# A change to a kernel

A Trainium2 kernel in Tile. Each change is traced through the code before it is run; then its result is given, and at the end why.

## The inputs

From the reference program:

~~~python
D_MODEL = 1024
BATCH = 1
SEQ = 1024
DEPTH = 1
N_META = 16
BLOCK = 128
N_PAD = BLOCK - N_META
SB_HEADS = 8
SB_HEAD_DIM = 64
SB_WIDTH = SB_HEADS * SB_HEAD_DIM
SSM_HEADS = 16
SSM_HEAD_DIM = 64
SSM_WIDTH = SSM_HEADS * SSM_HEAD_DIM
SSM_GROUPS = 2
SSM_STATE = 128
CONV_K = 4
CONV_CH = SSM_WIDTH + 2 * SSM_GROUPS * SSM_STATE
MLA_HEADS = 8
Q_LORA = 384
KV_LORA = 256
QK_NOPE = 64
QK_ROPE = 32
V_HEAD = 64
MLA_WIDTH = MLA_HEADS * V_HEAD
ROPE_BASE = 10000.0
MIX_WIDTH = SB_WIDTH + SSM_WIDTH + MLA_WIDTH
D_FF = -(-8 * D_MODEL // (3 * 256)) * 256
IN_SPLITS = (SB_WIDTH, SB_WIDTH, SB_WIDTH, SSM_WIDTH, CONV_CH, SSM_HEADS, Q_LORA, KV_LORA, QK_ROPE)
IN_DIM = 3 * SB_WIDTH + SSM_WIDTH + CONV_CH + SSM_HEADS + Q_LORA + KV_LORA + QK_ROPE
EPS = 1e-6
kernel_name = "hymba_sb_ssd_mla_hybrid"
F32 = jnp.float32
_drawn_inputs = setup_inputs
def setup_inputs(seed: int = 0) -> dict:
    key = jax.random.key(seed)
    ks = jax.random.split(key, 24)
    def dense(k, shape, fan_in):
        return jax.random.normal(k, shape, F32) * fan_in ** -0.5
    def gain(k, shape):
        return 1.0 + 0.02 * jax.random.normal(k, shape, F32)
    dt0 = jnp.exp(jax.random.uniform(ks[6], (DEPTH, SSM_HEADS), F32, math.log(1e-3), math.log(1e-1)))
    return {
        "x": jax.random.normal(ks[0], (BATCH, SEQ, D_MODEL), F32),
        "meta_tokens": jax.random.normal(ks[1], (N_META, D_MODEL), F32),
        "mix_norm_g": gain(ks[2], (DEPTH, D_MODEL)),
        "w_in": dense(ks[3], (DEPTH, D_MODEL, IN_DIM), D_MODEL),
        "conv_w": dense(ks[4], (DEPTH, CONV_K, CONV_CH), CONV_K),
        "conv_b": 0.02 * jax.random.normal(ks[5], (DEPTH, CONV_CH), F32),
        "dt_bias": dt0 + jnp.log(-jnp.expm1(-dt0)),
        "a_log": jnp.log(jax.random.uniform(ks[7], (DEPTH, SSM_HEADS), F32, 1.0, 16.0)),
        "d_skip": gain(ks[8], (DEPTH, SSM_HEADS)),
        "ssm_norm_g": gain(ks[9], (DEPTH, SSM_WIDTH)),
        "q_norm_g": gain(ks[10], (DEPTH, Q_LORA)),
        "w_uq": dense(ks[11], (DEPTH, Q_LORA, MLA_HEADS * (QK_NOPE + QK_ROPE)), Q_LORA),
        "kv_norm_g": gain(ks[12], (DEPTH, KV_LORA)),
        "w_ukv": dense(ks[13], (DEPTH, KV_LORA, MLA_HEADS * (QK_NOPE + V_HEAD)), KV_LORA),
        "w_out": dense(ks[14], (DEPTH, MIX_WIDTH, D_MODEL), MIX_WIDTH),
        "ffn_norm_g": gain(ks[15], (DEPTH, D_MODEL)),
        "w_gate": dense(ks[16], (DEPTH, D_MODEL, D_FF), D_MODEL),
        "w_up": dense(ks[17], (DEPTH, D_MODEL, D_FF), D_MODEL),
        "w_down": dense(ks[18], (DEPTH, D_FF, D_MODEL), D_FF),
        "final_norm_g": gain(ks[19], (D_MODEL,)),
    }
def setup_inputs(seed=0):
    import zlib
    import numpy as np
    out = dict(_drawn_inputs(seed))
    spreads = {}
    factors = {'mix_norm_g': 2.806,
     'conv_b': 3.101,
     'd_skip': 64.0,
     'ssm_norm_g': 15.896,
     'q_norm_g': 8.0,
     'kv_norm_g': 8.0,
     'ffn_norm_g': 4.675,
     'final_norm_g': 8.068}
    for name, (base, spread) in spreads.items():
        noise = np.random.default_rng([zlib.crc32(name.encode()), seed]).standard_normal(out[name].shape)
        drawn = base * np.exp(spread * noise) if base else spread * noise
        out[name] = __import__('jax').numpy.asarray(drawn.astype(out[name].dtype))
    for name, factor in factors.items():
        out[name] = (out[name] * factor).astype(out[name].dtype)
    return out
~~~

## The kernel

This version passes the check below. Parts that the changes do not touch are left out, as marked.

~~~python
import math
from contextlib import ExitStack
import numpy as np
import concourse.bass as bass
import concourse.tile as tile
from concourse import mybir
from concourse.masks import make_identity
from concourse._compat import with_exitstack
F32 = mybir.dt.float32
F32R = mybir.dt.float32r
BF16 = mybir.dt.bfloat16
AF = mybir.ActivationFunctionType
ALU = mybir.AluOpType
AX = mybir.AxisListType
PSUM = bass.MemoryType.PSUM
DRAM = bass.MemoryType.DRAM
D = 1024
KT = D // 128
SEQ = 1024
META = 16
T = SEQ + META
NQ = SEQ // 128
SB_HEADS = 8
MLA_HEADS = 8
SSM_HEADS = 16
CONV_CH = 1536
NCONV = CONV_CH // 128
Q_LORA = 384
KV_LORA = 256
D_FF = 2816
NF = D_FF // 128
NPLAIN = 2
EPS = 1e-6
NEG = -1e30
# ... lines 35 to 40 stand in the diff
    if n <= 512:
        return [(0, n)]
    blocks = i + 1
    if n <= 1024 and blocks <= 7:
        first = (blocks + 1) // 2 if blocks < 7 else 3
        a = 16 + 128 * first
        return [(0, a), (a, n - a)]
    a = 16 + 128 * 2
    return [(0, a), (a, 384), (a + 384, 384)]
@with_exitstack
def tile_hybrid_block(ctx: ExitStack, tc: tile.TileContext, a: dict):
    nc = tc.nc
    act, dve, pool, pe, sp = nc.scalar, nc.vector, nc.gpsimd, nc.tensor, nc.sync
    PE, DVE, ACT, SP = (getattr(mybir.EngineType, e) for e in ("PE", "DVE", "Activation", "SP"))
    def last_on(engine):
        return next(i for i in reversed(nc.cur_bb.bb.instructions) if i.engine == engine)
    def f32(ap):
        return ap.bitcast(F32)
    dram = ctx.enter_context(tc.tile_pool(name="dram", bufs=1, space=DRAM))
    const = ctx.enter_context(tc.tile_pool(name="const", bufs=1))
    wa = ctx.enter_context(tc.tile_pool(name="wa", bufs=2))
    s_vsb = dram.tile([T + 1, 512], F32, name="s_vsb")
    s_osbh = dram.tile([4, 128, SEQ], F32, name="s_osbh")
    s_osbl = dram.tile([4, 128, SEQ], F32, name="s_osbl")
    s_omla = dram.tile([4, 128, SEQ], F32, name="s_omla")
    s_ossm = dram.tile([8, 128, SEQ], F32, name="s_ossm")
    s_h = dram.tile([8, 128, SEQ], F32, name="s_h")
    s_hops = dram.tile([NF // 2, 8, 128, 512], F32, name="s_hops")
    s_w2 = dram.tile([NF // 2, 128, 512], F32, name="s_w2")
    s_hid = dram.tile([2 * NPLAIN, 128, SEQ], F32, name="s_hid")
    s_y = dram.tile([8, 128, SEQ], F32, name="s_y")
    s_xs = dram.tile([NCONV, 128, T], F32, name="s_xs")
    s_ckv = dram.tile([2, 128, T], F32, name="s_ckv")
    s_cq = dram.tile([3, 128, SEQ], F32, name="s_cq")
    s_kr = dram.tile([64, T], F32, name="s_kr")
    s_krot = dram.tile([32, T], F32, name="s_krot")
    s_kn = dram.tile([4, 128, T], F32, name="s_kn")
    s_qn = dram.tile([4, 128, SEQ], F32, name="s_qn")
    s_qr = dram.tile([2, 128, SEQ], F32, name="s_qr")
# ... lines 80 to 85 stand in the diff
    act.copy(identr, scratch[:, 0:128])
    ident = f32(identr)
    ones = const.tile([128, 128], F32, name="ones")
    dve.memset(ones, 1.0)
    halfcol = const.tile([128, 1], F32, name="halfcol")
    dve.memset(halfcol, 0.5)
    mhalf = const.tile([128, 9], F32, name="mhalf")
    dve.memset(mhalf, -0.5)
    sb_mask = const.tile([128, T], F32, name="sb_mask")
    mla_mask = const.tile([128, 512], F32, name="mla_mask")
    for m, base, fill in ((sb_mask, -1, 1.0), (mla_mask, 0, NEG)):
        pool.memset(m, 0.0)
        last = m[:, m.shape[1] - 128 :]
        pool.affine_select(
            out=last, in_=last, pattern=[[-1, 128]], compare_op=ALU.is_ge, fill=fill,
            base=base, channel_multiplier=1,
        )
    gmix = const.tile([128, KT], F32, name="gmix")
    sp.dma_start(gmix, a["gmix"])
    def load_w(src, cols=1024, wp=None, make=None):
        wp = wp or wa
        raw = wp.tile([128, 1024], F32, tag="wraw", bufs=1, name="wraw")
        sp.dma_start(raw[:, :cols], src)
        hi = make("whi") if make else wp.tile([128, 1024], F32R, tag="whi", name="whi")
        act.copy(hi[:, :cols], raw[:, :cols])
        lo = make("wlo") if make else wp.tile([128, 1024], F32R, tag="wlo", name="wlo")
        pool.tensor_tensor(lo[:, :cols], raw[:, :cols], f32(hi[:, :cols]), op=ALU.subtract)
        return hi, lo
    def dense_fm(dpool, w, nkt, m, mov, chunks, evac):
        hi, lo = w
        for c0, n in chunks:
            ps = dpool.tile([128, 512], F32, tag="d", name="d_ps")
            for kt in range(nkt):
                mh, ml = mov(kt, c0, n)
                wh = hi[:, kt * m : (kt + 1) * m]
                wl = lo[:, kt * m : (kt + 1) * m]
                pe.matmul(ps[:m, :n], wh, mh, start=(kt == 0), stop=False)
                pe.matmul(ps[:m, :n], wl, mh, start=False, stop=False)
                pe.matmul(ps[:m, :n], wh, ml, start=False, stop=(kt == nkt - 1))
            with tc.high_priority(offset=1000):
                evac(ps, c0, n)
    def token_rstd(cols, ps, squares, blocks, width, bufs=1):
        for e, (t0, w) in enumerate(blocks):
            for i, sq in enumerate(squares):
# ... lines 130 to 133 left out
        r = cols.tile([128, nb], F32, tag=f"rc{nb}", bufs=bufs, name="rc")
        e0 = 0
        if blocks[0][1] < 128:
            w = blocks[0][1]
            dve.memset(r[:, 0:1], 1.0)
            dve.tensor_scalar(r[:w, 0:1], ps[:w, 0:1], 1.0 / width, EPS, ALU.mult, ALU.add)
            e0 = 1
        dve.tensor_scalar(r[:, e0:nb], ps[:, e0:nb], 1.0 / width, EPS, ALU.mult, ALU.add)
        pool.tensor_tensor(r, r, mhalf[:, :nb], op=ALU.pow)
        return r
    def spread(row, r, blocks, t0):
        for e, (b0, w) in enumerate(blocks):
# ... lines 146 to 148 left out
    dpool = ctx.enter_context(tc.tile_pool(name="dpsum", bufs=2, space=PSUM))
    tp_st = ExitStack()
    tp = tp_st.enter_context(tc.tile_pool(name="tp", bufs=2, space=PSUM))
    def bank():
        return dpool.tile([128, 512], F32, tag="d", name="d_ps")
    hn_stack = ExitStack()
    ctx_sb = ExitStack()
    keep = hn_stack.enter_context(tc.tile_pool(name="keep", bufs=1))
# ... lines 157 to 159 left out
    fl = hn_stack.enter_context(tc.tile_pool(name="fl", bufs=2))
    def fill_tile(tag, name):
        return fl.tile([128, 388 if tag == "craw" else 384], F32, tag=tag, name=name)
    hnp = hn_stack.enter_context(tc.tile_pool(name="hnp", bufs=1))
# ... lines 164 to 166 left out
    p0 = p0_st.enter_context(tc.tile_pool(name="p0", bufs=1))
    ps0 = p0_st.enter_context(tc.tile_pool(name="ps0", bufs=1, space=PSUM))
    sbq = ctx_sb.enter_context(tc.tile_pool(name="sbq", bufs=4, side="right", reuse_waits="tile"))
    sbv = ctx_sb.enter_context(tc.tile_pool(name="sbv", bufs=2, side="right", reuse_waits="tile"))
    xT = p0.tile([128, KT, T], F32, name="xT")
    raws = [sbq.tile([128, 1024], F32, tag=tag, name="raw") for tag in ("KS", "KS", "K", "K")]
    sqs = [sbq.tile([128, 1024], F32, tag="Q", name="sqs") for _ in range(2)]
    def value_tile(name):
        return sbv.tile([128, 2304], F32R, tag="V", name=name)
    def load_x(i, pairs=range(0, KT, 2)):
        c = slice(CH_ALL[i][0], sum(CH_ALL[i]))
        for k in pairs:
            sp.dma_start(xT[:, k : k + 2, c], a["xT"][k : k + 2, :, c].rearrange("k p t -> p k t"))
    def first_weight(raw, src, hi, lo, engines, first_hi=None):
        m = 1024 // len(engines)
        for j, eng in enumerate(engines):
            c = slice(m * j, m * (j + 1))
            sp.dma_start(raw[:, c], src[:, c])
            if first_hi is dve and j == 0:
                dve.tensor_copy(hi[:, c], raw[:, c])
            else:
                act.copy(hi[:, c], raw[:, c])
            eng.tensor_tensor(lo[:, c], raw[:, c], f32(hi[:, c]), op=ALU.subtract)
        return hi, lo
    def first_operands(i):
        c = slice(CH_ALL[i][0], sum(CH_ALL[i]))
        for k in range(KT):
            g = gmix[:, k : k + 1]
            act.activation(HH[k][:, c], xT[:, k, c], AF.Identity, scale=g)
            dve.scalar_tensor_tensor(HL[k][:, c], xT[:, k, c], g, f32(HH[k][:, c]), ALU.mult, ALU.subtract)
    def chunk_squares(i):
        c0, n = CH_ALL[i]
# ... lines 199 to 204 left out
        for k in range(KT):
            x = xT[:, k, c0 : c0 + n]
            act.activation(squares[k], x, AF.Square)
            if k > 0:
                dve.tensor_tensor(acc, acc, squares[k], op=ALU.add)
        return acc
    def chunk_rstd(i, acc):
# ... lines 212 to 214 left out
        with tc.high_priority(offset=200):
# ... lines 216 to 219 left out
            act.copy(row[:, :n], rrow[:, :n])
        return r, row
    def normalise(i, row):
        c0, n = CH_ALL[i]
        c = slice(c0, c0 + n)
        for k in range(KT):
            hn = xT[:, k, c]
            dve.scalar_tensor_tensor(hn, hn, gmix[:, k : k + 1], row[:, :n], ALU.mult, ALU.mult)
            act.copy(HH[k][:, c], hn)
            (pool if k % 2 else dve).tensor_tensor(HL[k][:, c], hn, f32(HH[k][:, c]), op=ALU.subtract)
# ... lines 230 to 233 left out
    def hn_mov(kt, c0, n):
        return HH[kt][:, c0 : c0 + n], HL[kt][:, c0 : c0 + n]
    def hn_real(kt, c0, n):
        return HH[kt][:, META + c0 : META + c0 + n], HL[kt][:, META + c0 : META + c0 + n]
    def meta_tiles(work):
        tiles = [work.tile([128, 256], F32R, tag=f"pm{e}", bufs=1, name="pm") for e in range(2)]
# ... lines 240 to 242 left out
    def weighted_values(tp, pvp, work, j, rows, V, hh, dram_out, pm, base=None):
# ... lines 244 to 252 left out
        def split(pt, n):
            nb = 4 if work is not sbb else 2
            ph = work.tile([128, 512], F32R, tag="ph", bufs=nb, name="ph")
            pl = work.tile([128, 512], F32R, tag="pl", bufs=nb, name="pl")
            act.copy(ph[:, :n], pt[:, :n])
            dve.tensor_tensor(pl[:, :n], pt[:, :n], f32(ph[:, :n]), op=ALU.subtract)
            return ph, pl
        pt = tp.tile([128, 512], F32, tag="tp", name="ptm")
        pe.transpose(pt[:META, 0:128], pe_odd[:, 0:META], ident)
# ... lines 262 to 265 left out
        for g in range(j + 1):
            last = g == j
            pt = tp.tile([128, 512], F32, tag="tp", name="ptg")
            for e in range(2):
                k0 = META + 128 * (2 * g + e)
# ... lines 271 to 277 left out
        half = work.tile([64, 256], F32, tag="half", bufs=1, name="half")
# ... lines 279 to 315 left out
    def load_values(work, src, p, stage):
        cols = slice(128 * p, 128 * (p + 1))
        V = values_tile(work)
        for b0, parts in value_parts():
            raw = stage.tile([128, 5, 2, 64], F32, tag="vst", bufs=1, name="vst")
            for rows, bs in parts:
                dst = slice(b0 + bs.start, b0 + bs.stop)
# ... lines 323 to 327 left out
    def load_value_steps(work, stage, p):
        cols = slice(128 * p, 128 * (p + 1))
        V = values_tile(work)
        last = work.tile([128, 2, NQ], F32, tag="vlast", name="vlast")
        for half in (slice(0, 64), slice(64, 128)):
            for h in range(2):
                c0 = 128 * p + 64 * h
                src = s_vsb[META + 128 :: 128, c0 : c0 + 64].rearrange("b d -> d b")
                sp.dma_start(last[half, h], src)
        for b0, parts in value_parts():
            raw = stage.tile([128, 5, 2, 64], F32, tag="vst", bufs=1, name="vst")
            prev = stage.tile([128, 5, 2, 64], F32, tag="vsp", bufs=1, name="vsp")
            for rows, bs in parts:
                t0, _ = BLOCKS[b0 + bs.start]
                nb, n = bs.stop - bs.start, rows.stop - rows.start
                for dst, r0 in ((raw, 1 + t0), (prev, t0)):
                    src = s_vsb[r0 : r0 + nb * n, cols].rearrange("(b p) (h d) -> p b h d", p=n, h=2)
# ... lines 345 to 373 left out
        act.activation(d1, d1, AF.Exp, scale=-1.0)
# ... lines 375 to 389 left out
    def running_sums(d1):
# ... lines 391 to 403 left out
        for i, (t0, n) in enumerate(CH_ALL):
# ... lines 405 to 411 left out
            src = acs[:, n - 128 * nb : n].rearrange("h (b t) -> h b t", b=nb)
            sp.dma_start(s_sum[3 * i + 3 - nb : 3 * i + 3].rearrange("b h t -> h b t"), src)
    def conv_unit(u):
        lead = 4
        def evac(ps, t0, m):
# ... lines 417 to 422 left out
            for k in range(3):
                back = 3 - k
                skip = max(0, back - (c0 - t0))
# ... lines 426 to 510 left out
        def k_evac(ps, c0, n, row=None):
# ... lines 512 to 518 left out
        def q_evac(ps, c0, n, row=None):
# ... lines 520 to 527 left out
        return [wa.tile([128, 1024], F32R, tag=tag, name=name) for tag in ("whi", "wlo")]
# ... lines 529 to 533 left out
    first = chunk_squares(0)
# ... lines 535 to 553 left out
        c0, n = CH_ALL[i]
# ... lines 555 to 582 left out
    with ctx_sb as st:
        sbb = st.enter_context(tc.tile_pool(name="sbb", bufs=2, side="right", reuse_waits="tile"))
        sc = st.enter_context(tc.tile_pool(name="sc1", bufs=3, space=PSUM, reuse_waits="tile"))
        pvp = st.enter_context(tc.tile_pool(name="pv1", bufs=1, space=PSUM, reuse_waits="tile"))
# ... lines 587 to 624 left out
    def spread_row(row, r, blocks, chunks, scale=1.0):
        for c0, m in chunks:
# ... lines 627 to 632 left out
    ga = ctx.enter_context(tc.tile_pool(name="ga", bufs=1, side="right", reuse_waits="tile"))
    grow = ga.tile([128, T], F32, name="grow")
    with ExitStack() as st:
        la = st.enter_context(tc.tile_pool(name="la", bufs=1, side="right", reuse_waits="tile"))
        p2_st = ExitStack()
        p2 = p2_st.enter_context(tc.tile_pool(name="p2", bufs=2, side="right", reuse_waits="tile"))
        yps = st.enter_context(tc.tile_pool(name="yps", bufs=4, space=PSUM, reuse_waits="tile"))
# ... lines 640 to 644 left out
        def ssd_chunk(c):
# ... lines 646 to 651 left out
            X = p2.tile([128, D], F32, tag="X", name="X")
# ... lines 653 to 668 left out
            for g in range(2):
# ... lines 670 to 673 left out
                L = p2.tile([128, 8, 128], F32, tag="L", name="L")
# ... lines 675 to 688 left out
                if c > 0:
# ... lines 690 to 696 left out
                    def place(h):
                        return yd[64 * (h % 2) : 64 * (h % 2) + 64, 128 * (h // 2) : 128 * (h // 2 + 1)]
                if c < 8:
# ... lines 700 to 704 left out
                    else:
# ... lines 706 to 708 left out
                        dve.tensor_tensor(S[g], S[g], sps, op=ALU.add)
                if c > 0:
                    for h0 in range(0, 8, 2):
                        for h in (h0, h0 + 1):
                            pe.matmul(place(h), old[:, 64 * h : 64 * (h + 1)], ea[:, h, :], start=True, stop=False)
                        for h in (h0, h0 + 1):
                            hh = 8 * g + h
                            pe.matmul(place(h), X[:, hh * 64 : (hh + 1) * 64], L[:, h, :], start=False, stop=True)
                    for j in range(4):
                        x = xs[:, 4 * g + j]
                        dve.scalar_tensor_tensor(
                            x, x, dsk[:, 4 * g + j : 4 * g + j + 1], yd[:, 128 * j : 128 * (j + 1)], ALU.mult, ALU.add
# ... lines 721 to 734 left out
        def latent(src, nt, n, gain, r, blocks, chunks, scale=1.0):
            H, L = [], []
            for u in range(nt):
                raw = row_tile("lraw")
                sp.dma_start(raw[:, :n], src[u])
                hi = la.tile([128, T], F32R, tag="lat", bufs=6, name="lhi")
                lo = la.tile([128, T], F32R, tag="lat", bufs=6, name="llo")
                act.activation(hi[:, :n], raw[:, :n], AF.Copy, scale=gain[:, u : u + 1])
                dve.scalar_tensor_tensor(
                    lo[:, :n], raw[:, :n], gain[:, u : u + 1], f32(hi[:, :n]), ALU.mult, ALU.subtract
                )
                H.append(hi)
                L.append(lo)
            row = la.tile([128, T], F32, tag="lrow", bufs=1, name="lrow")
            spread_row(row, r, blocks, chunks, scale)
            return (lambda kt, c0, m: (H[kt][:, c0 : c0 + m], L[kt][:, c0 : c0 + m])), row
        def scaled_unit(w, nkt, mov, chunks, n, row, dst):
# ... lines 752 to 755 left out
            sp.dma_start(dst, t[:, :n])
# ... lines 757 to 761 left out
        dve.tensor_tensor(kx[0:32], kx[0:32], ky[0:32], op=ALU.add)
        sp.dma_start(s_krot, kx[0:32])
        ck_mov, ck_row = latent(s_ckv, 2, T, gkv, ck_r, BLOCKS, CH_ALL)
        wv = load_w(a["w_v"])
        for b, (t0, w) in enumerate(BLOCKS):
            ps = bank()
            for kt in range(2):
                ch, cl = ck_mov(kt, t0, w)
                ws = slice(512 * kt, 512 * kt + 512)
                pe.matmul(ps[:w], ch, wv[0][:, ws], start=(kt == 0), stop=False)
                pe.matmul(ps[:w], cl, wv[0][:, ws], start=False, stop=False)
                pe.matmul(ps[:w], ch, wv[1][:, ws], start=False, stop=(kt == 1))
            t = row_tile("vtok")
            act.activation(t[:w, :512], ps[:w], AF.Copy, scale=ck_r[:w, b : b + 1])
            act.dma_start(s_v[b, :w], t[:w, :512])
        wk = load_w(a["w_ukv"])
        for p in range(4):
            scaled_unit([x[:, 256 * p : 256 * (p + 1)] for x in wk], 2, ck_mov, CH_ALL, T, ck_row, s_kn[p])
        cq_mov, cq_row = latent(s_cq, 3, SEQ, gq, cq_r, real, CH_REAL, 1.0 / math.sqrt(96.0))
        ct, sn = row_tile("ct"), row_tile("sn")
        sp.dma_start(ct[:, :SEQ], a["q_cos"])
        sp.dma_start(sn[:, :SEQ], a["q_sin"])
        for t in (ct, sn):
            pool.tensor_tensor(t[:, :SEQ], t[:, :SEQ], cq_row[:, :SEQ], op=ALU.mult)
        for p in range(4):
            if p % 2 == 0:
                wq = load_w(a["w_uq"][p // 2], 768)
            scaled_unit([x[:, 384 * (p % 2) : 384 * (p % 2 + 1)] for x in wq], 3, cq_mov, CH_REAL, SEQ, cq_row, s_qn[p])
        wq = load_w(a["w_uq"][2], 768)
        w1, w2 = ([x[:, 384 * e : 384 * (e + 1)] for x in wq] for e in range(2))
        rot = [row_tile("rot") for _ in range(2)]
        for c0, n in CH_SHORT:
            c = slice(c0, c0 + n)
            banks = []
            dense_fm(dpool, w1, 3, 128, cq_mov, [(c0, n)], lambda ps, *_: banks.append(ps))
            dense_fm(dpool, w2, 3, 128, cq_mov, [(c0, n)], lambda ps, *_: banks.append(ps))
            for half, (op, ta, tb) in enumerate(((ALU.subtract, ct, sn), (ALU.add, sn, ct))):
                t = fill_tile("cacc", "rope")
                dve.tensor_tensor(rot[half][:, c], banks[0][:, :n], ta[:, c], op=ALU.mult)
                dve.tensor_tensor(t[:, :n], banks[1][:, :n], tb[:, c], op=ALU.mult)
                dve.tensor_tensor(rot[half][:, c], rot[half][:, c], t[:, :n], op=op)
        for half in range(2):
            sp.dma_start(s_qr[half], rot[half][:, :SEQ])
    def h_tile(name, dt=F32):
        return hp.tile([128, SEQ], dt, tag="h", name=name)
    def hid_tile(name, dt=F32R):
        return hid.tile([128, SEQ], dt, tag="hid", name=name)
    def h_tile(name, dt=F32):
        return hp.tile([128, SEQ], dt, tag="h", name=name)
    with ExitStack() as st:
        ml = st.enter_context(tc.tile_pool(name="ml", bufs=2, side="right", reuse_waits="tile"))
        mr = st.enter_context(tc.tile_pool(name="mr", bufs=2, side="right", reuse_waits="tile"))
        sc = st.enter_context(tc.tile_pool(name="sc4", bufs=3, space=PSUM, reuse_waits="tile"))
        pvp = st.enter_context(tc.tile_pool(name="pv4", bufs=1, space=PSUM, reuse_waits="tile"))
        def mla_load(h):
            p, hr = h // 2, slice(64 * (h % 2), 64 * (h % 2) + 64)
            out = []
            for cols, parts in (
                (SEQ, [(s_qn[p, hr], 0, 64), (s_qr[0, 16 * h : 16 * h + 16], 64, 80), (s_qr[1, 16 * h : 16 * h + 16], 80, 96)]),
                (T, [(s_kn[p, hr], 0, 64), (s_krot, 64, 96)]),
            ):
                raw = ml.tile([128, T], F32, tag="st", name="st")
                for src, r0, r1 in parts:
                    sp.dma_start(raw[r0:r1, :cols], src)
                hi = ml.tile([128, T], F32R, tag=f"hi{cols}", name="mhi")
                lo = ml.tile([128, T], F32R, tag=f"lo{cols}", name="mlo")
                for c in (slice(0, 512), slice(512, cols)):
                    act.copy(hi[:96, c], raw[:96, c])
                    pool.tensor_tensor(lo[:96, c], raw[:96, c], f32(hi[:96, c]), op=ALU.subtract)
                out += [hi, lo]
            return out
        def mla_row(proj, i, total):
            QH, QL, KH, KL = proj
            n_all = META + 128 * (i + 1)
# ... lines 836 to 841 left out
            banks = []
            for x, (c0, n) in enumerate(chunks):
# ... lines 844 to 848 left out
                if last:
                    dve.tensor_tensor_reduce(
                        ps[:, :n], ps[:, :n], mla_mask[:, 512 - n :], -1.0, sm[:, 0:1] if nch == 2 else -NEG,
                        ALU.add, ALU.min, sm[:, x : x + 1],
                    )
                else:
                    dve.tensor_reduce(sm[:, x : x + 1], ps[:, :n], AX.X, ALU.max, negate=True)
                banks.append((ps, c0, n))
            bias = sm[:, nch - 1 : nch]
            if nch > 2:
                bias = sm[:, 3:4]
                dve.tensor_reduce(bias, sm[:, 0:nch], AX.X, ALU.min)
            for x, (ps, c0, n) in enumerate(banks):
                acc = total if nch == 1 else sm[:, 4 + x : 5 + x]
                sign = -1.0 if x == nch - 1 else 1.0
                act.activation(pr[:, c0 : c0 + n], ps[:, :n], AF.Exp, scale=sign, bias=bias, accum_out=acc)
            if nch > 1:
                dve.tensor_reduce(total, sm[:, 4 : 4 + nch], AX.X, ALU.add)
            return pr
        def mla_head(c):
            nonlocal V
            p, h = c // 2, c % 2
            if h == 0:
                V = load_values(mr, s_v, p, ml)
            proj = mla_load(c)
            inv = mr.tile([128, NQ], F32, tag="inv", bufs=2, name="inv")
            for j in range(NQ // 2):
                rows = [mla_row(proj, i, inv[:, i : i + 1]) for i in (2 * j, 2 * j + 1)]
                weighted_values(tp, pvp, mr, j, rows, V, h, s_omla[p, 64 * h : 64 * (h + 1)], pms[j % 2])
                if j == 1 and c == MLA_HEADS - 1:
                    inverse_sums(c, inv, 0, NQ // 2)
            inverse_sums(c, inv, NQ // 2 if c == MLA_HEADS - 1 else 0, NQ)
        def inverse_sums(c, inv, i0, i1):
            n = i1 - i0
            pt = tp.tile([128, 512], F32, tag="tp", name="invt")
            pe.transpose(pt[:n, 0:128], inv[:, i0:i1], ident)
# ... lines 885 to 894 stand in the diff
        h_st = ExitStack()
        hp = h_st.enter_context(tc.tile_pool(name="hp", bufs=8, reuse_waits="tile"))
        gssm = ga.tile([128, KT], F32, name="gssm")
# ... lines 898 to 927 stand in the diff
            for f in range(KT):
                if f % nf == 0:
                    w = load_w(weights[f // nf])
# ... lines 931 to 939 stand in the diff
    def ffn_bank():
        return pp.tile([128, 512], F32, tag="b", name="b_ps")
    def split(hi, lo, value, eng):
        act.copy(hi, value)
        eng.tensor_tensor(lo, value, f32(hi), op=ALU.subtract)
    def sub(out, x, y):
        dve.tensor_tensor(out, x, y, op=ALU.subtract)
    def add(out, x, y, eng=None):
        (eng or dve).tensor_tensor(out, x, y, op=ALU.add)
    UH, UL = {}, {}
    cols = ctx.enter_context(tc.tile_pool(name="cols", bufs=1, side="right", reuse_waits="tile"))
    gffn = cols.tile([128, KT], F32, name="gffn")
    sp.dma_start(gffn, a["ffn_g"])
    gfin = cols.tile([128, KT], F32, name="gfin")
    sp.dma_start(gfin, a["fin_g"])
    hid = ctx.enter_context(tc.tile_pool(name="hid", bufs=9, side="right", reuse_waits="tile"))
    hic = ctx.enter_context(tc.tile_pool(name="hic", bufs=1, side="right", reuse_waits="tile"))
    hib = ctx.enter_context(tc.tile_pool(name="hib", bufs=2, side="right", reuse_waits="tile"))
    tq = ctx.enter_context(tc.tile_pool(name="tq", bufs=10, side="right", reuse_waits="tile"))
    ub_st = ExitStack()
    ub = ub_st.enter_context(tc.tile_pool(name="ub", bufs=5, side="right", reuse_waits="tile"))
    ue = ub_st.enter_context(tc.tile_pool(name="ue", bufs=2, side="right", reuse_waits="tile"))
    uc = ub_st.enter_context(tc.tile_pool(name="uc", bufs=1, side="right", reuse_waits="tile"))
    def q_tile(name):
        return tq.tile([128, 512], F32, tag="q", name=name)
    def row_sums(squares):
        blocks = [(128 * b, 128) for b in range(4)]
        r = token_rstd(cols, bank(), squares, blocks, D, bufs=2)
        return r, blocks
    def row_spread(r, blocks):
        ps = bank()
        spread(ps, r, blocks, 0)
        return ps
    def normed(k, c):
        u = hT[k][:, HALF[c]]
# ... lines 975 to 977 left out
    def hid_tile(name, dt=F32R):
        nonlocal nhid
        pl, bufs = {1: (hic, 1), 2: (hib, 2), 3: (hib, 2)}.get(nhid % 12, (hid, 9))
        nhid += 1
        return pl.tile([128, SEQ], dt, tag="hid", bufs=bufs, name=name)
    def raw_tile(pl, src=None, dt=F32):
        t = pl.tile([128, 1024], dt, tag="raw", bufs={"ub": 5, "ue": 2, "uc": 1}.get(pl.name, 8), name="raw")
        if src is not None:
            sp.dma_start(t, src)
        return t
    def banks4():
        return [ffn_bank(), ffn_bank(), ffn_bank(), bank()]
    def gather(banks, o0, s):
        for o in range(4):
            add(hT[o0 + o][:, s], hT[o0 + o][:, s], banks[o])
    def operand():
        t = hid_tile("op")
        return t[:, HALF[0]], t[:, HALF[1]]
    def u_late(nm, i, value, eng, make):
        t = make(nm, F32R)
        split(t[:, HALF[0]], t[:, HALF[1]], value, eng)
        UH.setdefault(nm, []).append(t[:, HALF[0]])
        UL.setdefault(nm, []).append(t[:, HALF[1]])
    t = [hid_tile("rows") for _ in range(6)]
    rows, inv = [], grow[:, :SEQ]
    homes = [(raw_tile(ue, dt=F32R), raw_tile(ue, dt=F32R)), (t[0], t[1]), (t[4], t[5]), (t[2], t[3])]
    for kt in range(4):
        hi, lo = homes[kt]
        raw = xr_raw() if kt < 3 else None
        for s in HALF if kt == 3 else (slice(0, SEQ),):
            x = raw if kt < 3 else q_tile("rraw")
            sp.dma_start(x, s_omla[kt, :, s])
            for half in range(2):
                sp.dma_start(inv[64 * half : 64 * half + 64, s], s_inv[2 * kt + half, s].partition_broadcast(64))
            eng = pool if kt < 3 else dve
            eng.tensor_tensor(x, x, inv[:, s], op=ALU.mult)
            split(hi[:, s], lo[:, s], x, eng)
        rows.append((hi, lo))
    xr_st.close()
    ws = [load_w(a["w_o1"][3][g], make=hid_tile if g % 2 else None) for g in range(4)]
    loaded = last_on(SP)
    f1_st = ExitStack()
    f1a = f1_st.enter_context(tc.tile_pool(name="f1a", bufs=1, reuse_waits="tile"))
    f1x = f1_st.enter_context(tc.tile_pool(name="f1x", bufs=6, reuse_waits="tile"))
    def f1_tile(pl, tag, bufs, cols=512, dt=F32):
        return pl.tile([128, cols], dt, tag=tag, bufs=bufs, name=tag)
    def load_first(src):
        hi, lo = load_w(src[0])
        return {i + 1: (hi[:, s], lo[:, s]) for i, s in enumerate(HALF)}
    class GateUp:
# ... lines 1028 to 1031 left out
        def load_early(self):
            for src in (a["w_gate"], a["w_up"]):
                raw = wa.tile([128, 1024], F32, tag="wraw", bufs=1, name="wraw")
                sp.dma_start(raw, src[2 * self.p])
                w = {}
                for i in (1, 2):
                    w[i] = f1_tile(f1x, "wh", 6, dt=F32R), f1_tile(f1x, "wl", 6, dt=F32R)
                    split(*w[i], raw[:, HALF[i - 1]], pool)
                self.w.append(w)
        def load(self, first=True):
            for j, src in enumerate((a["w_gate"], a["w_up"])):
                raw = [f1_tile(f1a, "raw", 4, 1024) for _ in range(2)]
                for e in range(2):
                    sp.dma_start(raw[e], src[2 * self.p + e])
                self.raw.append([raw[i][:, s] for i in range(2) for s in HALF])
                if not first:
                    self.w.append({})
                if len(self.w) == 2 or not first:
                    continue
                hi = wa.tile([128, 1024], F32R, tag="whi", name="whi")
                lo = wa.tile([128, 1024], F32R, tag="wlo", name="wlo")
                split(hi, lo, raw[0], pool)
                self.w.append({1: (hi[:, HALF[0]], lo[:, HALF[0]]), 2: (hi[:, HALF[1]], lo[:, HALF[1]])})
        def sums(self):
            if self.p == 0:
                self.s2 = [q_tile("s2") for _ in range(2)]
            else:
                both = wa.tile([128, 1024], F32, tag="wraw", bufs=1, name="s2")
                self.s2 = [both[:, s] for s in HALF]
            for s2, (a11, a12, a21, a22) in zip(self.s2, self.raw):
                sub(a21, a11, a21)
                sub(s2, a22, a21)
                add(a11, s2, a11)
                sub(a12, a12, s2)
        def split_sums(self, which=(6, 5, 7, 3, 4)):
            for i in which:
                for j in range(2):
                    a11, a12, a21, a22 = self.raw[j]
                    hi, lo = f1_tile(f1x, "wh", 6, dt=F32R), f1_tile(f1x, "wl", 6, dt=F32R)
                    split(hi, lo, {6: self.s2[j], 5: a11, 7: a21, 3: a12, 4: a22}[i], (dve, pool)[i in (6, 7, 4) or self.p == 0 and i == 5])
                    self.w[j][i] = hi, lo
        def product(self, i, u, bank, start, stop, part=slice(0, 8)):
            if i in self.before:
                self.before.pop(i)()
            banks, skip = bank, not start
            for j, k in [(j, k) for j in range(2) for k in range(4)][part]:
                hi, lo = self.w[j][i]
                ks = slice(128 * k, 128 * (k + 1))
                pe.matmul(banks[j], hi[:, ks], UH[u][k], start=start and k == 0, stop=False, skip_group_check=skip)
                pe.matmul(banks[j], lo[:, ks], UH[u][k], start=False, stop=False, skip_group_check=skip)
                pe.matmul(banks[j], hi[:, ks], UL[u][k], start=False, stop=stop and k == 3, skip_group_check=skip)
# ... lines 1083 to 1094 left out
        def hid_sums(self, q):
# ... lines 1096 to 1100 left out
            if q == 1:
                into(h[1], h[3], h[1], ALU.subtract)
                self.store(7, h[1])
                into(h[0], h[1], h[0], ALU.add)
                self.store(6, h[0])
                into(h[3], h[3], h[0], ALU.subtract)
                self.store(5, h[3])
            if q == 2:
                into(h[2], h[2], h[0], ALU.subtract)
# ... lines 1110 to 1113 left out
        def top_first(self):
            A = self.A = [ffn_bank() for _ in range(2)]
# ... lines 1116 to 1120 left out
        def top_second(self, part=slice(0, 8)):
# ... lines 1122 to 1150 left out
    NP = NF // 2
# ... lines 1152 to 1157 left out
    def last_rows(f, c):
        ps = (bank, ffn_bank)[c]()
        wh, wl = (x[:, 512 * (f % 2) : 512 * (f % 2 + 1)] for x in ws[f // 2])
        s = HALF[c]
        for kt, (hi, lo) in enumerate(rows):
            ks = slice(128 * kt, 128 * (kt + 1))
# ... lines 1164 to 1166 left out
        with tc.high_priority(offset=1000):
# ... lines 1168 to 1184 left out
    with tc.high_priority(offset=400):
# ... lines 1186 to 1191 left out
    for nm, u, k0 in (("B11", u11, 0), ("B21", u21, 4)):
# ... lines 1193 to 1204 left out
    with tc.high_priority(offset=100):
# ... lines 1206 to 1213 left out
        for w, src in zip(unit.w, (a["w_gate"], a["w_up"])):
            w.update(load_first(src))
    unit.top_first()
    with tc.high_priority(offset=400):
# ... lines 1218 to 1229 left out
    with tc.high_priority(offset=1000):
# ... lines 1231 to 1257 left out
    unit.before = {3: before3, 7: before7, 4: before4}
    unit.rest()
    for p in range(1, NP):
# ... lines 1261 to 1266 left out
        if p == NP - 1:
            ub_st.close()
            fr = ctx.enter_context(tc.tile_pool(name="fr", bufs=1, side="right", reuse_waits="tile"))
# ... lines 1270 to 1272 left out
    fo = ctx.enter_context(tc.tile_pool(name="fo", bufs=1, reuse_waits="tile"))
    f2 = ctx.enter_context(tc.tile_pool(name="f2", bufs=1, reuse_waits="tile"))
# ... lines 1275 to 1280 left out
    def operand():
        nonlocal nop
        t = fo.tile([128, 1024], F32R, tag="op", bufs=4, name="op") if nop % 16 >= 12 else hid_tile("op")
        nop += 1
        return t
    hT = [f2.tile([128, SEQ], F32, name=f"hF{k}") for k in range(KT)]
    both = wa.tile([128, 1024], F32, tag="wraw", bufs=1, name="E1")
    E1 = [t[:, s] for t in (grow, both) for s in HALF]
    pending = []
    def operands(i, p):
        raw = next_raw()
        left = raw[:, HALF[0]]
        a11, a21, a12, a22 = (a["w_down"][2 * p + e][:, s] for e in range(2) for s in HALF)
# ... lines 1294 to 1311 left out
            hi, lo = (wa.tile([128, 1024], F32R, tag=f"w{x}", name=f"w{x}") for x in ("hi", "lo"))
# ... lines 1313 to 1318 left out
    def product(i, banks, start):
        for p in range(NPLAIN, NP):
            hi, lo = operands(i, p)
            hh, hl = hi[:, HALF[1]], lo[:, HALF[1]]
            for o in range(4):
                os = slice(128 * o, 128 * (o + 1))
                first, last = start and p == NPLAIN, p == NP - 1
# ... lines 1326 to 1328 left out
    lo, hi = HALF
# ... lines 1330 to 1354 left out
    for f in range(2 * NPLAIN):
        parts = []
        for src in (a["w_down"][f], s_hid[f]):
# ... lines 1358 to 1363 left out
    def down(o, t0, n):
# ... lines 1365 to 1367 left out
        ps = ffn_bank()[:, :n]
        for e, (w, h) in enumerate(last):
            wh, wl = (x[:, os] for x in w[o // 4])
# ... lines 1371 to 1401 left out
        with tc.high_priority(offset=1000):
# ... lines 1403 to 1412 left out
        with tc.high_priority(offset=100):
# ... lines 1414 to 1421 left out
                t = f2.tile([128, 1024], F32, tag="raw", bufs=8, name="outt")[:, : ng * n].rearrange("p (o t) -> p o t", o=ng)
# ... lines 1423 to 1429 left out
    rstds = wa.tile([128, 1024], F32, tag="wraw", bufs=1, name="rstds")
    r0, _ = last_part(0, 512)
# ... lines 1432 to 1510 left out
~~~

## The check

Each version is built for the chip and then run in the instruction-level simulator with its race detector on. The run must end, and the outputs must be finite and agree with the reference within bounds. A version can fail by a data race, a semaphore race, a deadlock, NaN or inf, wrong values, a read of memory that it has not written, or a refusal by the build. The simulator fills memory that was never written with NaN and refuses most reads of bytes that still belong to an earlier tile. Tile gives a tile its slot at its first write; tiles of one tag take their slots in the order in which the code first writes them, while other ready work may be reordered; a deadlock over slots is found when the kernel is built.

## Change 1, to the kernel above

~~~diff
--- before.py
+++ after.py
@@ -35,6 +35,7 @@
 CH_ALL = [(0, 272), (272, 384), (656, 384)]
 CH_REAL = [(0, 512), (512, 512)]
 CH_SHORT = [(0, 384), (384, 384), (768, 256)]
+HALVES = (slice(0, 512), slice(512, 1024))
 BLOCKS = [(0, META)] + [(META + 128 * b, 128) for b in range(NQ)]
 def key_chunks(i):
     n = 16 + 128 * (i + 1)
@@ -80,6 +81,8 @@
     s_v = dram.tile([9, 128, 512], F32, name="s_v")
     s_sum = dram.tile([9, 16, 128], F32, name="s_sum")
     s_inv = dram.tile([MLA_HEADS, SEQ], F32, name="s_inv")
+    s_wo = dram.tile([4, 2, 128, 1024], F32, name="s_wo")
+    s_to = dram.tile([4, 128, 5, 512], F32, name="s_to")
     scratch = wa.tile([128, 1024], F32, tag="wraw", bufs=1, name="masks")
     make_identity(nc, scratch[:, 0:128])
     identr = const.tile([128, 128], F32R, name="identr")
@@ -885,10 +888,27 @@
             rows = mr.tile([NQ, 128], F32, tag="invr", bufs=1, name="invr")[:n]
             dve.reciprocal(rows, pt[:n, 0:128])
             sp.dma_start(s_inv[c, 128 * i0 : 128 * i1].rearrange("(i p) -> i p", p=128), rows)
+        wsp = hn_stack.enter_context(tc.tile_pool(name="wsp", bufs=4))
+        def weight_sums(quarters, out):
+            a11, a12, a21, a22 = t = [wsp.tile([128, 512], F32, tag="ws", name="ws") for _ in range(4)]
+            for dst, src in zip(t, quarters):
+                sp.dma_start(dst, src)
+            for i, (x, y, op, z) in enumerate(
+                ((a11, a21, ALU.subtract, a21), (a22, a21, ALU.subtract, a22), (a22, a11, ALU.add, a11), (a12, a22, ALU.subtract, a12))
+            ):
+                pool.tensor_tensor(z, x, y, op=op)
+                sp.dma_start(out[i], z)
+        def out_weight_sums(n):
+            op, cols = n // 2, HALVES[n % 2]
+            g1, g2 = a["w_o1"][1], a["w_o1"][2]
+            quarters = [w[:, cols] for w in (g1[op], g2[op], g1[2 + op], g2[2 + op])]
+            weight_sums(quarters, [s_wo[i, op, :, cols] for i in range(4)])
         V = None
         pms = meta_tiles(mr)
         for c in range(MLA_HEADS):
             mla_head(c)
+            if 1 <= c <= 4:
+                out_weight_sums(c - 1)
         gate_r = gate_units()
         spread_row(grow, gate_r, real, CH_REAL)
         hn_stack.close()
@@ -898,30 +918,19 @@
         sp.dma_start(gssm, a["ssm_g"])
         hT = [h_tile(f"hT{k}") for k in range(KT)]
         xr_st = ExitStack()
-        xr = xr_st.enter_context(tc.tile_pool(name="xr", bufs=10, reuse_waits="tile"))
+        xr = xr_st.enter_context(tc.tile_pool(name="xr", bufs=11, reuse_waits="tile"))
         def xr_tile(dt=F32R):
             return xr.tile([128, 1024], dt, tag="raw", name="raw")
         def xr_raw():
-            return xr.tile([128, 1024], F32, tag="tmp", bufs=2, name="xraw")
+            return xr.tile([128, 1024], F32, tag="tmp", bufs=3, name="xraw")
         def out_rows(src, k0, nk, weights):
-            H, L = [], []
-            for kt in range(k0, k0 + nk):
-                hi, lo = xr_tile(), xr_tile()
-                if src is s_ossm:
-                    raw = xr_raw()
-                    sp.dma_start(raw, src[kt])
-                    dve.tensor_tensor(raw, raw, grow[:, :SEQ], op=ALU.mult)
-                    act.activation(hi, raw, AF.Copy, scale=gssm[:, kt : kt + 1])
-                    dve.scalar_tensor_tensor(lo, raw, gssm[:, kt : kt + 1], f32(hi), ALU.mult, ALU.subtract)
-                H.append(hi)
-                L.append(lo)
-            if src is not s_ossm:
-                for c0, n in CH_REAL:
-                    for e in range(nk):
-                        for dst, part in zip((H[e], L[e]), src):
-                            sp.dma_start(f32(dst[:, c0 : c0 + n]), part[k0 + e, :, c0 : c0 + n])
-                for k in range(KT):
-                    sp.dma_start(hT[k], a["xT"][k, :, META:])
+            H, L = [xr_tile() for _ in range(nk)], [xr_tile() for _ in range(nk)]
+            for c0, n in CH_REAL:
+                for e in range(nk):
+                    for dst, part in zip((H[e], L[e]), src):
+                        sp.dma_start(f32(dst[:, c0 : c0 + n]), part[k0 + e, :, c0 : c0 + n])
+            for k in range(KT):
+                sp.dma_start(hT[k], a["xT"][k, :, META:])
             def mov(kt, c0, n):
                 return H[kt][:, c0 : c0 + n], L[kt][:, c0 : c0 + n]
             nf = KT // nk
@@ -931,9 +940,72 @@
                 def evac(ps, c0, n):
                     dve.tensor_tensor(hT[f][:, c0 : c0 + n], hT[f][:, c0 : c0 + n], ps, op=ALU.add)
                 dense_fm(dpool, [x[:, 128 * nk * (f % nf) :] for x in w], nk, 128, mov, CH_REAL, evac)
+        def state_operands():
+            lo, hi = HALVES
+            X = {i: [[xr_tile(), xr_tile()] for _ in range(2)] for i in (1, 2)}
+            for k in range(4):
+                x, y, z = (xr_raw() for _ in range(3))
+                for t, kt, i in ((x, k, 1), (y, 4 + k, 2)):
+                    sp.dma_start(t, s_ossm[kt])
+                    dve.scalar_tensor_tensor(t, t, gssm[:, kt : kt + 1], grow[:, :SEQ], ALU.mult, ALU.mult)
+                    h, l = (d[:, HALVES[k % 2]] for d in X[i][k // 2])
+                    act.copy(h, t[:, lo])
+                    dve.tensor_tensor(l, t[:, lo], f32(h), op=ALU.subtract)
+                pool.tensor_tensor(z[:, lo], y[:, hi], x[:, hi], op=ALU.subtract)
+                pool.tensor_tensor(x[:, hi], x[:, hi], x[:, lo], op=ALU.subtract)
+                pool.tensor_tensor(z[:, hi], y[:, hi], x[:, hi], op=ALU.subtract)
+                pool.tensor_tensor(y[:, lo], y[:, lo], z[:, hi], op=ALU.subtract)
+                act.dma_start(s_to[k, :, 0:1], x[:, hi].rearrange("p (o c) -> p o c", o=1))
+                act.dma_start(s_to[k, :, 1:3], y.rearrange("p (o c) -> p o c", o=2))
+                act.dma_start(s_to[k, :, 3:5], z.rearrange("p (o c) -> p o c", o=2))
+            return X
+        def state_rows():
+            X = state_operands()
+            place = {5: 0, 4: 1, 3: 2, 7: 3, 6: 4}
+            g1, g2 = a["w_o1"][1], a["w_o1"][2]
+            def operand(i, parts=range(2)):
+                X.setdefault(i, [])
+                for e in parts:
+                    raw, h, l = xr_raw(), xr_tile(), xr_tile()
+                    src = s_to[2 * e : 2 * e + 2, :, place[i]].rearrange("k p c -> p k c")
+                    sp.dma_start(raw.rearrange("p (k c) -> p k c", k=2), src)
+                    act.copy(h, raw)
+                    (dve, pool)[e].tensor_tensor(l, raw, f32(h), op=ALU.subtract)
+                    X[i].append((h, l))
+            def step(op, banks, i, start, out):
+                src = {1: g1[op], 2: g2[op], 4: g2[2 + op], 7: s_wo[0, op], 6: s_wo[1, op], 5: s_wo[2, op], 3: s_wo[3, op]}
+                wh, wl = load_w(src[i])
+                for e, ps in enumerate(banks):
+                    for k in range(4):
+                        ks = slice(512 * e + 128 * k, 512 * e + 128 * (k + 1))
+                        h, l = (t[:, HALVES[k % 2]] for t in X[i][k // 2])
+                        first, skip = start and k == 0, not start
+                        pe.matmul(ps, wh[:, ks], h, start=first, stop=False, skip_group_check=skip)
+                        pe.matmul(ps, wl[:, ks], h, start=False, stop=False, skip_group_check=skip)
+                        pe.matmul(ps, wh[:, ks], l, start=False, stop=k == 3, skip_group_check=skip)
+                    with tc.high_priority(offset=1000):
+                        for half, c in out:
+                            t = hT[4 * half + 2 * op + e][:, HALVES[c]]
+                            dve.tensor_tensor(t, t, ps, op=ALU.add)
+            operand(6, (0,))
+            for n, turn in enumerate(
+                (
+                    ((1, ((0, 1), (1, 0), (1, 1))), (2, ((0, 0),))),
+                    ((6, ((1, 0),)), (5, ((1, 1),)), (3, ((0, 1),))),
+                    ((7, ((1, 1),)), (4, ((1, 0),))),
+                )
+            ):
+                if n == 1:
+                    operand(6, (1,))
+                if n > 0:
+                    for i in ((5, 3), (7, 4))[n - 1]:
+                        operand(i)
+                for op in range(2):
+                    banks = [bank(), bank()]
+                    for j, (i, out) in enumerate(turn):
+                        step(op, banks, i, j == 0, out)
         out_rows((s_osbh, s_osbl), 0, 4, a["w_o1"][0])
-        out_rows(s_ossm, 0, 4, a["w_o1"][1])
-        out_rows(s_ossm, 4, 4, a["w_o1"][2])
+        state_rows()
     tp_st.close()
     pp = ctx.enter_context(tc.tile_pool(name="pp", bufs=6, space=PSUM, reuse_waits="tile"))
     HALF = (slice(0, 512), slice(512, 1024))
~~~

### Trace

1. Hunks in order.
 - `HALVES` is added: column slices 0:512 and 512:1024.
 - DRAM tiles `s_wo` [4, 2, 128, 1024] and `s_to` [4, 128, 5, 512] are added.
 - `wsp` (bufs=4, tag `ws`, 2 KiB per tile) opens on `hn_stack`. `weight_sums` and `out_weight_sums` fill `s_wo`, called for c = 1..4.
 - `xr` goes from 10 to 11 slots for tag `raw`, and from 2 to 3 for tag `tmp`.
 - `out_rows` loses its `s_ossm` branch.
 - `state_operands` and `state_rows` replace two `out_rows` calls with seven block products. They use `s_to`, `hT`, tags `raw`, `tmp`, `whi`, `wlo` and `wraw`, and two `d` banks of `dpool`.

2. Weight sums. The calls use n = 0..3: op = 0, 0, 1, 1 and columns lo, hi, lo, hi. All of `s_wo[i, op]` is therefore written for both ops. The quarters are a11 = g1[op], a12 = g2[op], a21 = g1[2+op], a22 = g2[2+op]. By hand:
 - out[0] = A11-A21 (S3)
 - out[1] = A22-S3 = A21+A22-A11 (S2)
 - out[2] = S2+A11 (S1)
 - out[3] = A12-S2 (S4)

 In the in-place chain, `a22` holds S2 before `a11` and `a12` use it, so the order is right. The Pool operands are all SBUF, which is legal. The stores read tiles that later Pool operations only read. The next call's four tiles reuse slots whose readers precede them in the code, so no cycle arises there.

3. Row sums. x is state row tile k and y is tile 4+k, both multiplied by `gssm` and `grow`. `grow` is written by `spread_row(grow, gate_r, real, CH_REAL)` before these reads, and `gssm` by its DMA.
 - z[lo] = B22-B12 = T3
 - x[hi] = B12-B11 = T1
 - z[hi] = B22-T1 = T2
 - y[lo] = B21-T2 = -T4

 Does overwriting `x[:, hi]` spoil z[lo]? No: z[lo] is computed first. Does overwriting `y[:, lo]` spoil B21 for X[2]? Its `act.copy` and subtract come earlier in code order, and Tile tracks that write-after-read.

4. DRAM places. Slot 0 is T1. `y` fills slots 1 and 2 with -T4 and B22, and `z` fills slots 3 and 4 with T3 and T2. `place = {5: 0, 4: 1, 3: 2, 7: 3, 6: 4}` gives P5 with T1, P4 with -T4, P3 with B22, P7 with T3 and P6 with T2. In `src`, 7 is S3, 6 is S2, 5 is S1, 3 is S4 and 4 is A22. Every pairing matches. The operand source is [2, 128, 512] rearranged to [128, 2, 512], which equals the view of `raw`.

5. Output sums, with bank contents accumulating over a turn.
 - Turn 0: P1 goes to C12, C21 and C22; P1+P2 goes to C11.
 - Turn 1: P6 goes to C21; P6+P5 to C22; P6+P5+P3 to C12.
 - Turn 2: P7 goes to C22; P7-P4 goes to C21.

 Totals: C12 = P1+P6+P5+P3, C21 = P1+P6+P7-P4, C22 = P1+P6+P5+P7. These are the right products. The weight columns `512 * e + 128 * k` match the old layout, and the `hT` index 4·half+2·op+e matches too.

6. PSUM use. Each turn's first matmul per bank has start=True. Later steps have start=False onto bits already set. The Trainium skill's PSUM page says a matmul without the first flag accumulates where the bit is set, and that a synchronised read mid-group is allowed. DVE reads the bank and Tile orders the same-bank pair. No wrong sum arises here.

7. Do the `raw` slots suffice? First the start. `out_rows` creates 8 tiles (4 H, 4 L), and their last readers are its own matmuls. `state_operands` creates 2·2·2 = 8: three take free slots, the rest wait for `out_rows`, which needs nothing later. `operand(6, (0,))` adds 2. Live: 8+2 = 10 of 11, so turn 0 can run.

8. Turn 1, before any of its steps. `operand(6, (1,))` creates 2 tiles, so operand 6 holds 4. `for i in ((5, 3), (7, 4))[n - 1]` then runs `operand(5)` for 4 and `operand(3)` for 4. The operands of turn 0 are free once both its ops are done, so they leave the count. The total for turn 1 is 4+4+4 = 12 tiles of tag `raw`, against `bufs=11`.

 The twelfth in first-write order is `l` of `X[3][1]`. It must wait for one of the other eleven to be released.

9. Can one of them be released first? Follow the readers. `for op in range(2)` wraps the whole turn, so each of operands 6, 5 and 3 is read by op=0 and again by op=1. The earliest possible release is an operand 6 tile, after its last matmul in op=1, step 6. Operand 5 is read in op=1 too, later still, and so is operand 3.

 Op=0's step 3 reads `X[3][1]` at k = 2 and 3, for e = 0 and e = 1, so it needs the twelfth tile.

10. Could op=1's step 6 be scheduled ahead of op=0's step 3? It writes new `bank()` tiles of tag `d`, and `dpool` has bufs=2. Op=0's two banks hold both slots. Bank e=0 is read by its `out` addition after step 3 at k=3, and bank e=1 likewise. Neither can be released before the twelfth tile exists. So reordering PE work does not help.

 The cycle is:
 - `l` of X[3][1] waits for an operand slot.
 - That slot waits for op=1's step 6 or later.
 - That step waits for a `d` bank.
 - That bank waits for op=0's step 3.
 - Op=0's step 3 reads `l` of X[3][1].

11. Recheck of the count. `xr_tile` passes no bufs, so it takes the pool's 11. `xr_raw` has tag `tmp`, a separate set of 3, and lends no slot. One part of an operand is h and l, each [128, 1024], covering two k tiles; two parts cover four. The count of 12 stands. Turn 2 would need only 8.

12. Remaining places. `tmp` holds x, y and z together, exactly 3, and each trip's readers precede the next trip. SBUF grows by 8 KiB for `wsp` while `hn_stack` is open, and by 8 KiB for `xr`; the total cannot be formed from the printed lines. The `wraw`, `whi` and `wlo` tiles in `step` rotate with readers earlier in the code, except where stalled by the cycle above.

13. Weighing. The algebra, DRAM coverage and PSUM flags all close. The slot shortage in turn 1 is certain on every schedule: twelve tiles must coexist in eleven slots while both banks are held. The unformed space total remains a lesser risk. The forecast is a deadlock over slots, reported when the kernel is built.

Verdict before the run: it deadlocks (chance of passing: 4 in 100).

### Result

The version deadlocked.

~~~text
DeadlockException: Deadlock detected!
Tile raw_11478 (needed by I-11481, InstTensorTensor from kernel.py::973) is waiting for a slot of tag 'raw' (without tag= or offset=, a tile's tag is its name) of pool 'xr' (bufs=11); all of that tag's slots are held by raw_11307, raw_11308, raw_11453, raw_11454, raw_11459, raw_11460, raw_11465, raw_11466, raw_11471, raw_11472, raw_11477.
Tile xraw_11690 (needed by I-11693, InstDMACopy from kernel.py::971) is waiting for a slot of tag 'tmp' of pool 'xr' (bufs=3); all of that tag's slots are held by xraw_11476, xraw_11678, xraw_11684.
Tile d_ps_11580 (needed by I-11588, InstMatmult from kernel.py::983) is waiting for a slot of tag 'd' of pool 'dpsum' (bufs=2); all of that tag's slots are held by d_ps_11482, d_ps_11483.
Tile wraw_11646 (needed by I-11647, InstDMACopy from kernel.py::111) is waiting for a slot of tag 'wraw' (without tag= or offset=, a tile's tag is its name) of pool 'wa' (bufs=1); all of that tag's slots are held by wraw_11614.
Tile whi_11616 (needed by I-11617, InstTensorCopy from kernel.py::113) is waiting for a slot of tag 'whi' (without tag= or offset=, a tile's tag is its name) of pool 'wa' (bufs=2); all of that tag's slots are held by whi_11550, whi_11584.
If the tiles on a line above must be live at the same time, raise bufs= for their tag or give some of them another tag.
  line 1578, in kernel: with tile.TileContext(nc, schedule_with_timeline_sim=True) as tc:
~~~

## Trying a fix

Steps 8 to 10 found this. `raw_11478` is the twelfth tile, `l` of `X[3][1]`; its eleven holders are operands 6, 5 and the rest of 3. `d_ps_11580` is op=1's bank, kept out by op=0's `d_ps_11482` and `d_ps_11483`. The other three lines follow.

~~~diff
--- before.py
+++ after.py
@@ -1001,8 +1001,8 @@
                     for i in ((5, 3), (7, 4))[n - 1]:
                         operand(i)
-                for op in range(2):
-                    banks = [bank(), bank()]
-                    for j, (i, out) in enumerate(turn):
-                        step(op, banks, i, j == 0, out)
+                banks = [[bank(), bank()], [tp.tile([128, 512], F32, tag="tp", name="o_ps") for _ in range(2)]]
+                for j, (i, out) in enumerate(turn):
+                    for op in range(2):
+                        step(op, banks[op], i, j == 0, out)
         out_rows((s_osbh, s_osbl), 0, 4, a["w_o1"][0])
         state_rows()
~~~

Both ops now finish step 6 before step 5, with op=1 in the two `tp` banks, still open and idle here. Eight tiles serve steps 6 and 5; the last tile of operand 3 takes a slot that operand 6 leaves. The same holds for operand 4 in turn 2. No SBUF is added, and each bank keeps its sums and read order. A fault hidden behind the deadlock, such as a race or wrong values, remains the main risk. Chance of passing: 85 in 100.

The patched version passed the check.

The run confirms that the deadlock is gone and the outputs agree, in the simulator only, as the patched version was not run on a chip. The patch cures the fault: op=1 has banks of its own and its step 6 comes before op=0's step 3, so operand 6 can leave before the twelfth tile is written. Turn 2 differs from what was written before the run: its operands 7 and 4 make only eight tiles, so operand 4 takes slots that turn 1's operands leave and need not wait for operand 7. It keeps the whole change and adds no SBUF. It gives up the two `tp` banks, and op=0's banks are held while op=1's steps run. No other printed place needs the same repair.

## Why change 1 failed

The rule comes from the message: a tile waits while every slot of its tag is held, so one of the holders must be able to leave before the waiting tile's own reader runs. The operand count and the bank count come from the code.

Before the change, `out_rows` made eight tiles of tag `raw` against ten slots. Its products read nothing made after them, so a later call's tiles could always wait for them.

The trace in hindsight. The forecast was right. Steps 8 to 10 decided it: the operand count of turn 1, the second read of each operand under op=1, and the two `d` banks that keep op=1 from running ahead. Step 12 left the SBUF total open. The patched version passed with the pool sizes of the change as they stood, so that space was enough. The algebra of steps 2 to 5 was not run in the failing version, as no program was built; the patched version keeps it, and its outputs agreed with the reference.

To carry over. When a block product keeps operands across an outer loop, count every operand tile that the last pass still reads against the `bufs` of its tag. Then check whether anything that the earlier pass holds, such as PSUM banks, stops that pass from running early.
